# A change to a kernel

A Trainium2 kernel in Tile. Each change is traced through the code before it is run; then its result is given, and at the end why.

## The inputs

From the reference program:

~~~python
D_MODEL = 1024
BATCH = 1
SEQ = 1024
DEPTH = 2
HEAD_DIM = 64
D_ATTN = D_MODEL // 2
ATTN_HEADS = D_ATTN // HEAD_DIM
Q_BLOCK = 128
D_CONV = D_MODEL // 4
CONV_K = 3
D_POOL = D_MODEL // 4
POOL_WINDOWS = (2, 4, 8, 16)
POOL_GROUPS = len(POOL_WINDOWS)
POOL_GROUP_DIM = D_POOL // POOL_GROUPS
POOL_OUT_DIM = D_MODEL // POOL_GROUPS
N_BRANCHES = 3
D_FF = -(-8 * D_MODEL // (3 * 256)) * 256
EPS = 1e-6
IN_SIZES = (D_ATTN, D_ATTN, D_ATTN, ATTN_HEADS, D_CONV, D_CONV, D_CONV, D_POOL, N_BRANCHES * D_MODEL)
D_IN = sum(IN_SIZES)
IN_SPLITS = tuple(int(v) for v in np.cumsum(IN_SIZES)[:-1])
kernel_name = "fox_conv_pool_gated_hybrid"
_drawn_inputs = setup_inputs
def setup_inputs(seed: int = 0) -> dict:
    key = jax.random.key(seed)
    ks = jax.random.split(key, 16)
    nrm = lambda k, shape, fan_in: jax.random.normal(k, shape, jnp.float32) * (fan_in ** -0.5)
    return {
        "x": jax.random.normal(ks[0], (BATCH, SEQ, D_MODEL), jnp.float32),
        "norm_mix_g": 1.0 + 0.02 * jax.random.normal(ks[1], (DEPTH, D_MODEL), jnp.float32),
        "w_in": nrm(ks[2], (DEPTH, D_MODEL, D_IN), D_MODEL),
        "forget_b": jax.random.uniform(ks[3], (DEPTH, ATTN_HEADS), jnp.float32, 2.0, 5.0),
        "q_norm_g": 1.0 + 0.02 * jax.random.normal(ks[4], (DEPTH, HEAD_DIM), jnp.float32),
        "k_norm_g": 1.0 + 0.02 * jax.random.normal(ks[5], (DEPTH, HEAD_DIM), jnp.float32),
        "w_attn_out": nrm(ks[6], (DEPTH, D_ATTN, D_MODEL), D_ATTN),
        "conv_w": nrm(ks[7], (DEPTH, CONV_K, D_CONV), CONV_K),
        "w_conv_out": nrm(ks[8], (DEPTH, D_CONV, D_MODEL), D_CONV),
        "pool_w": nrm(ks[9], (DEPTH, POOL_GROUPS, POOL_GROUP_DIM, POOL_OUT_DIM), POOL_GROUP_DIM),
        "pool_scale": 1.0 + 0.1 * jax.random.normal(ks[10], (DEPTH, D_MODEL), jnp.float32),
        "w_o": nrm(ks[11], (DEPTH, D_MODEL, D_MODEL), D_MODEL),
        "norm_ffn_g": 1.0 + 0.02 * jax.random.normal(ks[12], (DEPTH, D_MODEL), jnp.float32),
        "w_ffn_in": nrm(ks[13], (DEPTH, D_MODEL, 2 * D_FF), D_MODEL),
        "w_ffn_out": nrm(ks[14], (DEPTH, D_FF, D_MODEL), D_FF),
    }
def setup_inputs(seed=0):
    import zlib
    import numpy as np
    out = dict(_drawn_inputs(seed))
    spreads = {}
    factors = {'q_norm_g': 8.0, 'k_norm_g': 8.0, 'norm_ffn_g': 3.173}
    for name, (base, spread) in spreads.items():
        noise = np.random.default_rng([zlib.crc32(name.encode()), seed]).standard_normal(out[name].shape)
        drawn = base * np.exp(spread * noise) if base else spread * noise
        out[name] = __import__('jax').numpy.asarray(drawn.astype(out[name].dtype))
    for name, factor in factors.items():
        out[name] = (out[name] * factor).astype(out[name].dtype)
    return out
~~~

## The kernel

This version passes the check below. Parts that the changes do not touch are left out, as marked.

~~~python
from collections import deque
from contextlib import ExitStack
import concourse.bass as bass
import concourse.tile as tile
from concourse import mybir
from concourse._compat import with_exitstack
from concourse.masks import make_identity
F32 = mybir.dt.float32
F32R = mybir.dt.float32r
AF = mybir.ActivationFunctionType
ALU = mybir.AluOpType
PSUM = bass.MemoryType.PSUM
DRAM = bass.MemoryType.DRAM
P = 128
S = 1024
D = 1024
KT = D // P
NH = 2
HN = S // NH
L = 2
HEADS = 8
HD = 64
PAIRS = HEADS // 2
DIN = 5640
OFF_Q, OFF_K, OFF_V, OFF_F = 0, 512, 1024, 1536
OFF_CX, OFF_CB, OFF_CC, OFF_PX, OFF_G = 1544, 1800, 2056, 2312, 2568
DFF = 2816
FB = DFF // P
EPS = 1e-6
NEG = -1.0e30
GROUPS = [(0, 2), (2, 4), (6, 4), (10, 4), (14, 4), (18, 4)]
LOOK = 2
FINE = 4
GATES = (2, 3, 3, 3, 4)
class Unit:
    def __init__(self, specs, run, fine=1):
        self.specs = specs
        self.fine = fine
        self.run = run
@with_exitstack
def trunk_kernel(ctx: ExitStack, tc: tile.TileContext, x, norm_mix_g, w_in, forget_b, q_norm_g, k_norm_g,
                 w_attn_out, conv_w, w_conv_out, pool_w, pool_scale, w_o, norm_ffn_g, w_ffn_in, w_ffn_out, out):
    nc = tc.nc
    V, A, G, T = nc.vector, nc.scalar, nc.gpsimd, nc.tensor
    const = ctx.enter_context(tc.tile_pool(name="const", bufs=1))
    dr = ctx.enter_context(tc.tile_pool(name="dr", bufs=1, space=DRAM))
    ps = ctx.enter_context(tc.tile_pool(name="ps", bufs=1, space=PSUM))
    idf = const.tile([P, P], F32, name="idf")
    make_identity(nc, idf)
    idr = const.tile([P, P], F32R, name="idr")
    V.tensor_copy(out=idr, in_=idf)
    cst = ExitStack()
    sp_ = cst.enter_context(tc.tile_pool(name="cst", bufs=1))
    stage = sp_.tile([P, P], F32, name="stage")
    maskr = const.tile([P, P], F32R, name="maskr")
    G.memset(stage, 0.0)
    G.affine_select(out=stage, in_=stage, pattern=[[-1, P]], compare_op=ALU.is_ge, fill=NEG, base=0,
                    channel_multiplier=1)
    V.tensor_copy(out=maskr, in_=stage)
    stage1 = sp_.tile([P, P], F32, name="stage1")
    G.memset(stage1, 1.0)
    ones = const.tile([P, P], F32R, name="ones")
    V.tensor_copy(out=ones, in_=stage1)
    stage2 = sp_.tile([P, P], F32, name="stage2")
# ... lines 65 to 67 left out
    bones = const.tile([P, P], F32R, name="bones")
    V.tensor_copy(out=bones, in_=stage2)
    eps8 = const.tile([P, 1], F32, name="eps8")
    G.memset(eps8, EPS * D / P)
    def columns(src, n, name):
        t = const.tile([P, L, n], F32, name=name)
        nc.sync.dma_start(out=t, in_=src.rearrange("l (k p) -> p l k", p=P))
        return t
    x_first = True
    gm = const.tile([P, L, KT], F32, name="gm")
    gf = const.tile([P, L, KT], F32, name="gf")
    psc = const.tile([P, L, KT], F32, name="psc")
    cw = const.tile([P, L, 3, 2], F32, name="cw")
    gq = const.tile([P, L], F32, name="gq")
    gk = const.tile([P, L], F32, name="gk")
    fb = const.tile([HEADS, L], F32, name="fb")
    G.dma_start(out=gm, in_=norm_mix_g.rearrange("l (k p) -> p l k", p=P))
    for e in range(2):
        G.dma_start(out=gq[e * HD:(e + 1) * HD, :], in_=q_norm_g.rearrange("l p -> p l"))
        G.dma_start(out=gk[e * HD:(e + 1) * HD, :], in_=k_norm_g.rearrange("l p -> p l"))
    G.dma_start(out=fb, in_=forget_b.rearrange("l p -> p l"))
    G.dma_start(out=gf, in_=norm_ffn_g.rearrange("l (k p) -> p l k", p=P))
    G.dma_start(out=psc, in_=pool_scale.rearrange("l (k p) -> p l k", p=P))
    for l in range(L):
        G.dma_start(out=cw[:, l], in_=conv_w[l].rearrange("j (c p) -> p j c", p=P))
    gqs = const.tile([P, L], F32, name="gqs")
    V.tensor_scalar(out=gqs, in0=gq, scalar1=HD ** -0.5, scalar2=None, op0=ALU.mult)
    rw = const.tile([P, 2], F32, name="rw")
    icnt = const.tile([P, 2, 16], F32, name="icnt")
    for g in range(4):
        w = 2 << g
        rows = slice((g % 2) * HD, (g % 2 + 1) * HD)
        G.memset(rw[rows, g // 2:g // 2 + 1], 1.0 / w)
        G.memset(icnt[rows, g // 2, :], 1.0 / w)
        for c in range(w - 1):
            G.memset(icnt[rows, g // 2, c:c + 1], 1.0 / (c + 1))
    cst.close()
    wp = ctx.enter_context(tc.tile_pool(name="wp", bufs=4))
    hp = ctx.enter_context(tc.tile_pool(name="hp", bufs=1))
    xs = {}
    def xspill(m, n, src):
        t = dr.tile([P, HN], F32, tag=f"xs{m}{n}", name=f"xs{m}{n}")
        G.dma_start(out=t, in_=src)
        xs[m, n] = t
    plan = deque()
    loaded = deque()
    def load(spec, pool=None, tag="w", size=1024):
        pool, bufs = (wp, 3) if pool is None else (pool, 1)
        src, shape = spec[0:2]
        copies = spec[2] if len(spec) > 2 else 1
        cnt = shape[0] * shape[1]
        raw = wp.tile([P, 1024], F32, tag="wr", name="wr", bufs=2)
        rv = raw[:, 0:cnt]
        step_ = P // copies
        for c in range(copies):
            nc.sync.dma_start(out=rv[c * step_:(c + 1) * step_].rearrange("p (a b) -> p a b", b=shape[-1]), in_=src)
        hi = pool.tile([P, size], F32R, tag=tag + "h", name=tag + "h", bufs=bufs)
        lo = pool.tile([P, size], F32R, tag=tag + "l", name=tag + "l", bufs=bufs)
        A.copy(out=hi[:, 0:cnt], in_=rv)
        V.tensor_tensor(out=lo[:, 0:cnt], in0=rv, in1=hi[:, 0:cnt].bitcast(F32), op=ALU.subtract)
        view = lambda t: t[:, 0:cnt].rearrange("p (a b) -> p a b", b=shape[-1])
        return view(hi), view(lo)
    def load_f(spec):
        src, shape = spec
        raw = wp.tile([P, 1024], F32, tag="wr", name="wr", bufs=2)
        rv = raw[:, 0:KT * HEADS].rearrange("p (a b) -> p a b", b=HEADS)
        nc.sync.dma_start(out=rv, in_=src)
        hi = wp.tile([P, 1024], F32R, tag="wh", name="wh", bufs=3)
        hv = hi.rearrange("p (a b) -> p a b", b=P)
        V.memset(hi.bitcast(F32), 0.0)
        V.tensor_copy(out=hv[:, :, 0:HEADS], in_=rv)
        V.tensor_tensor(out=hv[:, :, 32:32 + HEADS], in0=rv, in1=hv[:, :, 0:HEADS].bitcast(F32), op=ALU.subtract)
        return hv, None
    def prefetch():
        pending = sum(len(u.specs) for u in plan if u in loaded_w)
        for u in plan:
            if u in loaded_w:
                continue
            if pending and pending + len(u.specs) > LOOK:
                break
            loaded_w[u] = [load_f(s) if s[1] == "f" else load(s) for s in u.specs]
            pending += len(u.specs)
    loaded_w = {}
    current = [None]
    def step():
        while True:
            if current[0] is None:
                if not plan:
                    return False
                u = plan[0]
                if u not in loaded_w:
                    prefetch()
                w = loaded_w.pop(u)
                plan.popleft()
                prefetch()
                current[0] = u.run(w)
            try:
                next(current[0])
                run_later()
                return True
            except StopIteration:
                current[0] = None
    later = []
    def defer(fn, steps=3):
        later.append([steps, fn])
    def run_later(all_=False):
        for e in list(later):
            e[0] -= 1
            if e[0] <= 0 or all_:
                later.remove(e)
                e[1]()
    def drain():
        while step():
            pass
        while later:
            run_later(True)
    def wspec(src, rows, c0, cols):
        return (src[rows[0]:rows[1], c0:c0 + cols].rearrange("(k p) m -> p k m", p=P), ((rows[1] - rows[0]) // P, cols))
    wide_tags = ["d0", "d1", "d2", "pv", "qk", "pt", "qk", "pt"]
    dense_tags = [wide_tags]
    dense_at = [0]
    def dbank():
        tags = dense_tags[0]
        t = tags[dense_at[0] % len(tags)]
        dense_at[0] += 1
        return ps.tile([P, HN], F32, tag=t, name="dps", bufs=2 if t in ("qk", "pt") else 1)
    def mm3(dst, ws, rs, start=True, stop=True):
        n = len(ws)
        for k in range(n):
            (wh, wl), (rh, rl) = ws[k], rs[k]
            T.matmul(dst, lhsT=wh, rhs=rh, start=start and k == 0, stop=False)
            T.matmul(dst, lhsT=wh, rhs=rl, start=False, stop=False)
            T.matmul(dst, lhsT=wl, rhs=rh, start=False, stop=stop and k == n - 1)
    def hilo(hi, lo, src, eng=None):
        A.copy(out=hi, in_=src)
        V.tensor_tensor(out=lo, in0=src, in1=hi.bitcast(F32), op=ALU.subtract)
    def rsqrt_rep(pool, psum, inv_n, ytag, ttag):
        y = pool.tile([P, HN], F32, tag=ytag, name="ry")
        t = pool.tile([P, HN], F32, tag=ttag, name="rt")
        A.activation(out=y, in_=psum, func=AF.Ln, scale=inv_n)
        A.activation(out=y, in_=y, func=AF.Exp, scale=-0.5)
        A.activation(out=t, in_=y, func=AF.Square)
        V.scalar_tensor_tensor(out=t, in0=psum, scalar=-0.5 * inv_n, in1=t, op0=ALU.mult, op1=ALU.mult)
        V.scalar_tensor_tensor(out=y, in0=t, scalar=1.5, in1=y, op0=ALU.add, op1=ALU.mult)
        return y
    h = {}
    acc = {}
    def square_acc(pool, m, n, src):
        if m == 0:
            acc[n] = pool.tile([P, HN], F32, tag=f"acc{n}", name=f"acc{n}")
            A.activation(out=acc[n], in_=src, func=AF.Square)
        else:
            t = pool.tile([P, HN], F32, tag="sq", name="sq", bufs=2)
            A.activation(out=t, in_=src, func=AF.Square)
            V.tensor_tensor(out=acc[n], in0=acc[n], in1=t, op=ALU.add)
    def norm(pool, n, xt, g, spill):
        sh = pool.tile([P, HN], F32R, tag="sh", name="sh")
        sl = pool.tile([P, HN], F32R, tag="sl", name="sl")
        A.activation(out=sh, in_=acc[n], func=AF.Identity, bias=eps8[:, 0:1])
        V.scalar_tensor_tensor(out=sl, in0=acc[n], scalar=eps8[:, 0:1], in1=sh.bitcast(F32), op0=ALU.add,
                               op1=ALU.subtract)
        pss = dbank()
        T.matmul(pss, lhsT=ones, rhs=sh, start=True, stop=False)
        T.matmul(pss, lhsT=ones, rhs=sl, start=False, stop=True)
        r = rsqrt_rep(pool, pss, 1.0 / D, "ny", "nt")
        for k in range(KT):
            hf = pool.tile([P, HN], F32, tag="hf", name="hf", bufs=2)
            V.scalar_tensor_tensor(out=hf, in0=xt[k, n], scalar=g[:, k:k + 1], in1=r, op0=ALU.mult, op1=ALU.mult)
            hh = hp.tile([P, HN], F32R, tag=f"hh{k}{n}", name=f"hh{k}{n}")
            hl = hp.tile([P, HN], F32R, tag=f"hl{k}{n}", name=f"hl{k}{n}")
            hilo(hh, hl, hf)
            h[k, n] = (hh, hl)
            if spill:
                xspill(k, n, xt[k, n])
    def rhs_h(n):
        return [h[k, n] for k in range(KT)]
    def proj_unit(spec, evac, order=None):
        def run(w):
            wh, wl = w[0]
            for n in range(NH):
                b = dbank()
                rh = rhs_h(n)
                kf = KT // FINE
                for f in range(FINE):
                    mm3(b, [(wh[:, k, :], wl[:, k, :]) for k in range(f * kf, (f + 1) * kf)], rh[f * kf:(f + 1) * kf],
                        start=f == 0, stop=f == FINE - 1)
                    if f < FINE - 1:
                        yield
                evac(n, b)
                yield
        return Unit([spec], run, FINE)
    def merged_units(units):
        def run(w):
            gens, at = [], 0
            for u in units:
                gens.append(u.run(w[at:at + len(u.specs)]))
                at += len(u.specs)
            for n in range(NH):
                for u, g in zip(units, gens):
                    for _ in range(u.fine):
                        next(g)
                        yield
        return Unit([s for u in units for s in u.specs], run)
    stack = ExitStack()
    xp = stack.enter_context(tc.tile_pool(name="xp", bufs=1))
    def xtile(m, n):
        return xp.tile([P, HN], F32, tag=f"x{m}{n}", name=f"x{m}{n}")
    for n in range(NH):
        xin = [xp.tile([P, D], F32, tag="xin", name="xin", bufs=8) for i in range(4)]
        vs = xp.tile([P, 4], F32, tag="vs", name="vs", bufs=2)
        ys = xp.tile([P, 4], F32, tag="ys", name="ys", bufs=2)
        ts = xp.tile([P, 4], F32, tag="ts", name="ts", bufs=2)
        for i in range(4):
            nc.sync.dma_start(out=xin[i], in_=x[0, (n * 4 + i) * P:(n * 4 + i + 1) * P, :])
            junk = xp.tile([P, D], F32, tag="junk", name="junk", bufs=2)
            A.activation(out=junk, in_=xin[i], func=AF.Square, accum_out=vs[:, i:i + 1])
        V.tensor_scalar(out=vs, in0=vs, scalar1=1.0 / D, scalar2=EPS, op0=ALU.mult, op1=ALU.add)
        A.activation(out=ys, in_=vs, func=AF.Ln)
        A.activation(out=ys, in_=ys, func=AF.Exp, scale=-0.5)
        V.tensor_tensor(out=ts, in0=ys, in1=ys, op=ALU.mult)
        V.scalar_tensor_tensor(out=ts, in0=vs, scalar=-0.5, in1=ts, op0=ALU.mult, op1=ALU.mult)
        V.scalar_tensor_tensor(out=ys, in0=ts, scalar=1.5, in1=ys, op0=ALU.add, op1=ALU.mult)
        for i in range(4):
            V.tensor_scalar(out=xin[i], in0=xin[i], scalar1=ys[:, i:i + 1], scalar2=None, op0=ALU.mult)
        for m in range(KT):
            b = dbank()
            for i in range(4):
                T.transpose(b[:, i * P:(i + 1) * P], xin[i][:, m * P:(m + 1) * P], idf)
            hh = hp.tile([P, HN], F32R, tag=f"hh{m}{n}", name=f"hh{m}{n}")
            hl = hp.tile([P, HN], F32R, tag=f"hl{m}{n}", name=f"hl{m}{n}")
            g = gm[:, 0, m:m + 1]
            A.activation(out=hh, in_=b, func=AF.Identity, scale=g)
            V.scalar_tensor_tensor(out=hl, in0=b, scalar=g, in1=hh.bitcast(F32), op0=ALU.mult, op1=ALU.subtract)
            h[m, n] = (hh, hl)
    for l in range(L):
        stack.close()
        stack = ExitStack()
        ap = stack.enter_context(tc.tile_pool(name=f"ap{l}", bufs=1))
        dense_tags[0] = ["d0", "d1", "pv", "qk", "pt", "qk", "pt"]
        win = w_in[l]
        adr = {}
        tgate, spilled = {}, set()
        negc_dram = dr.tile([HEADS, S], F32, tag="negc", name="negc")
        sp = ap.tile([HEADS, S], F32, tag="lg", name="sp", bufs=3)
        def f_evac(n, b):
            cols = slice(n * HN, (n + 1) * HN)
            z = ap.tile([HEADS, HN], F32, tag="t0", name="z", bufs=2)
            e = ap.tile([HEADS, HN], F32, tag="t1", name="e")
            u = ap.tile([HEADS, HN], F32, tag="t2", name="u")
            ln = ap.tile([HEADS, HN], F32, tag="t3", name="ln")
            A.copy(out=z, in_=b[32:32 + HEADS, :])
            V.scalar_tensor_tensor(out=z, in0=b[0:HEADS, :], scalar=fb[:, l:l + 1], in1=z, op0=ALU.add, op1=ALU.add)
            V.scalar_tensor_tensor(out=e, in0=z, scalar=-1.0, in1=z, op0=ALU.mult, op1=ALU.min)
            A.activation(out=e, in_=e, func=AF.Exp)
            V.tensor_scalar(out=u, in0=e, scalar1=1.0, scalar2=None, op0=ALU.add)
            A.activation(out=ln, in_=u, func=AF.Ln)
            V.scalar_tensor_tensor(out=u, in0=u, scalar=-1.0, in1=e, op0=ALU.add, op1=ALU.subtract)
            V.tensor_tensor(out=ln, in0=ln, in1=u, op=ALU.subtract)
            V.tensor_scalar(out=z, in0=z, scalar1=-1.0, scalar2=0.0, op0=ALU.mult, op1=ALU.max)
            V.tensor_tensor(out=z, in0=z, in1=ln, op=ALU.add)
            V.tensor_tensor_scan(out=sp[:, cols], data0=z, data1=z,
                                 initial=0.0 if n == 0 else sp[:, n * HN - 1:n * HN], op0=ALU.add, op1=ALU.bypass)
            G.dma_start(out=negc_dram[:, cols], in_=sp[:, cols])
        def f_run(w):
            hv, _ = w[0]
            for n in range(NH):
                b = dbank()
                for k in range(KT):
                    T.matmul(b, lhsT=hv[:, k, :], rhs=h[k, n][0], start=k == 0, stop=False)
                    T.matmul(b, lhsT=hv[:, k, :], rhs=h[k, n][1], start=False, stop=k == KT - 1)
                f_evac(n, b)
                yield
        f_unit = Unit([(win[:, OFF_F:OFF_F + HEADS].rearrange("(k p) m -> p k m", p=P), "f")], f_run)
        heads = {}
        def pair_tiles(p):
            d = {}
            for nm in ("ka", "kb", "kl", "va", "vb"):
                d[nm] = ap.tile([P, S], F32R, tag=nm, name=f"{nm}{p}", bufs=2)
            heads[p] = d
        def qk_evac(p, which):
            def evac(n, b):
                if which == "q" and n == 0:
                    pair_tiles(p)
                qf = ap.tile([P, HN], F32, tag="t0", name="qf", bufs=2)
                A.copy(out=qf, in_=b)
                sq = ap.tile([P, HN], F32, tag="t1", name="qsq")
                A.activation(out=sq, in_=b, func=AF.Square)
                sh = ap.tile([P, HN], F32R, tag="t2", name="qsh")
                sl = ap.tile([P, HN], F32R, tag="t3", name="qsl")
                V.tensor_scalar(out=sh, in0=sq, scalar1=EPS, scalar2=None, op0=ALU.add)
                V.scalar_tensor_tensor(out=sl, in0=sq, scalar=EPS, in1=sh.bitcast(F32), op0=ALU.add, op1=ALU.subtract)
                defer(lambda: scale_qk(p, which, n, qf, sh, sl))
            return evac
        def scale_qk(p, which, n, qf, sh, sl):
            d = heads[p]
            cols = slice(n * HN, (n + 1) * HN)
            pss = ps.tile([P, HN], F32, tag="d2", name="pss")
            T.matmul(pss, lhsT=bones, rhs=sh, start=True, stop=False)
            T.matmul(pss, lhsT=bones, rhs=sl, start=False, stop=True)
            r = rsqrt_rep(ap, pss, 1.0 / HD, "t2", "t1")
            gcol = (gqs if which == "q" else gk)[:, l:l + 1]
            V.scalar_tensor_tensor(out=qf, in0=qf, scalar=gcol, in1=r, op0=ALU.mult, op1=ALU.mult)
            lo, hi = slice(0, HD), slice(HD, P)
            if which == "q":
                qa = ap.tile([P, HN], F32R, tag="qa", name="qa", bufs=3)
                qb = ap.tile([P, HN], F32R, tag="qb", name="qb", bufs=3)
                A.copy(out=qa[lo], in_=qf[lo])
                A.copy(out=qb[hi], in_=qf[hi])
                V.tensor_tensor(out=qa[hi], in0=qf[lo], in1=qa[lo].bitcast(F32), op=ALU.subtract)
                V.tensor_tensor(out=qb[lo], in0=qf[hi], in1=qb[hi].bitcast(F32), op=ALU.subtract)
                d["qa", n], d["qb", n] = qa, qb
            else:
                A.copy(out=d["ka"][lo, cols], in_=qf[lo])
                A.copy(out=d["kb"][hi, cols], in_=qf[hi])
                A.copy(out=d["ka"][hi, cols], in_=qf[lo])
                A.copy(out=d["kb"][lo, cols], in_=qf[hi])
                V.tensor_tensor(out=d["kl"][lo, cols], in0=qf[lo], in1=d["ka"][lo, cols].bitcast(F32),
                                op=ALU.subtract)
                V.tensor_tensor(out=d["kl"][hi, cols], in0=qf[hi], in1=d["kb"][hi, cols].bitcast(F32),
                                op=ALU.subtract)
        def v_evac(p):
            def evac(n, b):
                vf = ap.tile([P, HN], F32, tag="t0", name="vf", bufs=2)
                A.copy(out=vf, in_=b)
                defer(lambda: turn_v(p, n, vf), 2)
            return evac
        def turn_v(p, n, vf):
            d = heads[p]
            tb = ps.tile([P, HN], F32, tag="d2", name="vtp")
            for j in range(4):
                T.transpose(tb[:, j * P:(j + 1) * P], vf[:, j * P:(j + 1) * P], idf)
            tv = tb.rearrange("p (j e c) -> p j e c", j=4, e=2)
            for e, nm in enumerate(("va", "vb")):
                dv = d[nm].rearrange("p (j c) -> p j c", c=P)[:, n * 4:(n + 1) * 4, :]
                A.copy(out=dv[:, :, 0:HD], in_=tv[:, :, e, :])
                V.tensor_tensor(out=dv[:, :, HD:P], in0=tv[:, :, e, :], in1=dv[:, :, 0:HD].bitcast(F32),
                                op=ALU.subtract)
        def qkv_units(p):
            return [proj_unit(wspec(win, (0, D), OFF_Q + p * P, P), qk_evac(p, "q")),
                    proj_unit(wspec(win, (0, D), OFF_K + p * P, P), qk_evac(p, "k")),
                    proj_unit(wspec(win, (0, D), OFF_V + p * P, P), v_evac(p))]
        def gate_evac(br, m, pool, bufs, spill):
            def evac(n, b):
                t = pool().tile([P, HN], F32, tag="tg", name="tg", bufs=bufs)
                A.activation(out=t, in_=b, func=AF.Tanh, scale=0.5)
                if spill:
                    td = dr.tile([P, HN], F32, tag=f"td{br}{m}{n}", name="td")
                    G.dma_start(out=td, in_=t)
                    spilled.add((br, m, n))
                    t = td
                tgate[br, m, n] = t
            return evac
        def gate_unit(bm, pool=lambda: ap, bufs=1, spill=True):
            br, m = bm
            return proj_unit(wspec(win, (0, D), OFF_G + br * D + m * P, P), gate_evac(br, m, pool, bufs, spill))
# ... lines 423 to 425 left out
        def load_negc(p):
            for c in range(NH):
                for e in range(2):
                    hrow = negc_dram[2 * p + e:2 * p + e + 1, :]
                    t = ap.tile([P, HN], F32, tag="negcb", name="negcb", bufs=6)
                    nc.sync.dma_start(out=t, in_=hrow[:, c * HN:(c + 1) * HN].broadcast_to([P, HN]))
                    negc[p, e, c] = t
        def chunks(i):
            n_s = (i + 1) * P
            return [(c, c * HN, min(n_s, (c + 1) * HN)) for c in range(-(-n_s // HN))]
        def scores(ch):
# ... lines 437 to 442 left out
            lg = ap.tile([P, S], F32, tag="lg", name="lg", bufs=3)
            mx = ap.tile([P, 4], F32, tag="mx", name="mx", bufs=4)
            for c, c0, c1 in chunks(i):
                qk = ps.tile([P, HN], F32, tag="qk", name="qk", bufs=2)
# ... lines 447 to 462 left out
        def turn(ch, lg):
            p, i, e = ch
            res = []
            for c, c0, c1 in chunks(i):
                n = (c1 - c0) // P
                pt = ps.tile([P, HN], F32, tag="pt", name="pt", bufs=2)
                for j in range(n):
                    T.transpose(pt[:, j * P:(j + 1) * P], lg[:, c0 + j * P:c0 + (j + 1) * P], idf)
                pp = ap.tile([P, 4, 2, P], F32R, tag="pp", name="pp", bufs=3)
# ... lines 472 to 476 left out
        def values(ch, pps):
            p, i, e = ch
            vs = heads[p]["va" if e == 0 else "vb"]
            if e == 0:
                pvs[p, i] = ps.tile([P, 2, 2, P], F32, tag="pv", name="pv")
            pv = pvs[p, i]
            for c, c0, c1 in chunks(i):
                for j in range(c0 // P, c1 // P):
                    T.matmul(pv[:, e], lhsT=vs[:, j * P:(j + 1) * P], rhs=pps[c][:, j - c0 // P], start=j == 0, stop=j == i)
            if e == 0:
                return
            n = i // 4
            if i % 4 == 0:
                afs[p, n] = ap.tile([P, HN], F32, tag="af", name="af")
            af = afs[p, n]
            tmp = ap.tile([HD, 2, 2, P], F32, tag="tmpv", name="tmpv")
            A.copy(out=tmp, in_=pv[HD:P])
            V.tensor_tensor(out=tmp, in0=pv[0:HD], in1=tmp, op=ALU.add)
            for ee in range(2):
                V.tensor_tensor(out=af[ee * HD:(ee + 1) * HD, i % 4 * P:(i % 4 + 1) * P], in0=tmp[:, ee, 0],
                                in1=tmp[:, ee, 1], op=ALU.add)
            if i % 4 == 3:
                at = ap.tile([P, 2, HN], F32R, tag="at", name="at")
                hilo(at[:, 0, :], at[:, 1, :], af)
                adr[p, n] = dr.tile([P, 2, HN], F32R, tag=f"ad{p}{n}", name="ad")
                G.dma_start(out=adr[p, n], in_=at)
        gates = deque((br, m) for br in range(3) for m in range(KT))
        def some_gates(n, **kw):
            return [gate_unit(gates.popleft(), **kw) for _ in range(n)]
        u0 = qkv_units(0)
        first = merged_units([f_unit] + u0[0:2])
        if l == 0:
            plan.append(first)
        else:
            next_first.run = first.run
        plan.append(u0[2])
        plan.extend(some_gates(GATES[0]))
        drain()
        dense_tags[0] = ["d0", "d1"]
        chain = [(p, i, e) for p in range(PAIRS) for i in range(S // P) for e in range(2)]
        total = sum(3 * (i + 2) for i in range(S // P)) * 2
        lgs, pps = {}, {}
        quota = [0.0, 0]
        def fill(ch):
            quota[0] += per_pair * (ch[1] + 2) / total
            while quota[1] < round(quota[0]):
                step()
                quota[1] += 1
        per_pair = 0
        for k in range(len(chain) + 2):
            if k < len(chain):
                ch = chain[k]
                if ch[1] == 0 and ch[2] == 0:
# ... lines 530 to 532 left out
                    if p < PAIRS - 1:
                        q, k_, v = qkv_units(p + 1)
                        us = [q, us[0], k_, us[1], v] + us[2:]
                    plan.extend(us)
                    per_pair = FINE * NH * len(us)
                    quota[:] = [0.0, 0]
# ... lines 539 to 550 left out
        dense_tags[0] = wide_tags
        stack.close()
        stack = ExitStack()
        up_ = stack.enter_context(tc.tile_pool(name=f"up{l}", bufs=1))
        bp = stack.enter_context(tc.tile_pool(name=f"bp{l}", bufs=1))
        cstack = ExitStack()
        cp = cstack.enter_context(tc.tile_pool(name=f"cp{l}", bufs=1))
        a_rhs = {}
        for n in range(NH):
            for p in range(PAIRS):
                t = bp.tile([P, 2, HN], F32R, tag=f"a{p}{n}", name="art")
                G.dma_start(out=t, in_=adr[p, n])
                a_rhs[p, n] = (t[:, 0, :], t[:, 1, :])
        PADW = 16
        def wide(at, name):
            return cp.tile([P, PADW + S], F32, tag=f"c{at}", name=name)
        cu = {}
        cc_t, z_t, cv_t = {}, {}, {}
        def cc_evac(c):
            def evac(n, b):
                if n == 0:
                    cc_t[c] = wide(0, "cc")
                A.copy(out=cc_t[c][:, n * HN:(n + 1) * HN], in_=b)
            return evac
        def cx_evac(c):
            def evac(n, b):
                if n == 0:
                    z_t[c] = wide(1, "z")
                    cv_t[c] = wide(2, "cv")
                    V.memset(z_t[c][:, 0:2], 0.0)
                z, cv = z_t[c], cv_t[c][:, n * HN:(n + 1) * HN]
                o = n * HN
                V.tensor_tensor(out=z[:, 2 + o:2 + o + HN], in0=b, in1=cc_t[c][:, o:o + HN], op=ALU.mult)
                V.tensor_scalar(out=cv, in0=z[:, o:o + HN], scalar1=cw[:, l, 0, c:c + 1], scalar2=None, op0=ALU.mult)
                for j in (1, 2):
                    V.scalar_tensor_tensor(out=cv, in0=z[:, o + j:o + j + HN], scalar=cw[:, l, j, c:c + 1], in1=cv,
                                           op0=ALU.mult, op1=ALU.add)
            return evac
        def cb_evac(c):
            def evac(n, b):
                cv = cv_t[c][:, n * HN:(n + 1) * HN]
                V.tensor_tensor(out=cv, in0=b, in1=cv, op=ALU.mult)
                uh = up_.tile([P, HN], F32R, tag=f"cuh{c}{n}", name="cuh")
                ul = up_.tile([P, HN], F32R, tag=f"cul{c}{n}", name="cul")
                hilo(uh, ul, cv)
                cu[c, n] = (uh, ul)
            return evac
        px_t, pd = {}, {}
        def px_evac(c):
            def evac(n, b):
                if n == 0:
                    px_t[c] = wide(3, "px")
                    V.memset(px_t[c][:, 0:PADW], 0.0)
                A.copy(out=px_t[c][:, PADW + n * HN:PADW + (n + 1) * HN], in_=b)
                if n == 1:
                    sa = wide(4, "sa")
                    sb = wide(5, "sb")
                    V.memset(sa[:, 0:PADW], 0.0)
                    V.memset(sb[:, 0:PADW], 0.0)
                    px = px_t[c]
                    def shift_add(dst, src, sh, rows=slice(0, P)):
                        V.tensor_tensor(out=dst[rows, PADW:], in0=src[rows, PADW:], in1=src[rows, PADW - sh:-sh],
                                        op=ALU.add)
                    up = slice(HD, P)
                    shift_add(sa, px, 1)
                    if c == 0:
                        shift_add(sb, sa, 2, up)
                        res = ((slice(0, HD), sa), (up, sb))
                    else:
                        shift_add(sb, sa, 2)
                        shift_add(sa, sb, 4)
                        shift_add(sb, sa, 8, up)
                        res = ((slice(0, HD), sa), (up, sb))
                    for rows, s in res:
                        V.tensor_tensor(out=s[rows, PADW:PADW + 16], in0=s[rows, PADW:PADW + 16],
                                        in1=icnt[rows, c, :], op=ALU.mult)
                        V.tensor_tensor(out=s[rows, PADW:PADW + 16], in0=s[rows, PADW:PADW + 16],
                                        in1=px[rows, PADW:PADW + 16], op=ALU.subtract)
                        V.scalar_tensor_tensor(out=s[rows, PADW + 16:], in0=s[rows, PADW + 16:],
                                               scalar=rw[rows, c:c + 1], in1=px[rows, PADW + 16:], op0=ALU.mult,
                                               op1=ALU.subtract)
                    for nn in range(NH):
                        sc = slice(PADW + nn * HN, PADW + (nn + 1) * HN)
                        for e, (rows, s) in enumerate(res):
                            t = up_.tile([P, HN], F32R, tag=f"pd{2 * c + e}{nn}", name="pd")
                            orows = up if e == 0 else slice(0, HD)
                            A.copy(out=t[rows], in_=s[rows, sc])
                            V.tensor_tensor(out=t[orows], in0=s[rows, sc], in1=t[rows].bitcast(F32), op=ALU.subtract)
                            pd[2 * c + e, nn] = t
# ... lines 640 to 647 left out
        gp = stack.enter_context(tc.tile_pool(name=f"gp{l}", bufs=1))
        plan.extend(some_gates(len(gates) - 4, pool=lambda: gp, bufs=8))
        plan.extend(some_gates(4, pool=lambda: gp, bufs=8, spill=False))
        def get_t(br, m, n):
            t = tgate[br, m, n]
            if (br, m, n) in spilled:
                s = gp.tile([P, HN], F32, tag="tin", name="tin", bufs=4)
                nc.sync.dma_start(out=s, in_=t)
                return s
            return t
        mg = {}
        side = {}
        def merge_unit(mm):
            specs = [wspec(w_attn_out[l], (0, 512), mm * 2 * P, 2 * P)]
            def run(w):
                wh, wl = w[0]
                if mm % 2 == 0:
                    mh = mm // 2
                    side["c"] = load(wspec(w_conv_out[l], (0, 256), mh * 4 * P, 4 * P), gp, "wc")
                    src = pool_w[l, 2 * mh:2 * mh + 2].rearrange("g c d -> c g d")
                    side["p"] = load((src, (2, 256), 2), gp, "wq", 512)
                (ch, cl), (qh, ql) = side["c"], side["p"]
                for m in (2 * mm, 2 * mm + 1):
                    g = m // 2
                    c2 = slice(m % 2 * P, (m % 2 + 1) * P)
                    c4 = slice(m % 4 * P, (m % 4 + 1) * P)
                    rows = slice((g % 2) * HD, (g % 2 + 1) * HD)
                    for n in range(NH):
                        ts = [get_t(br, m, n) for br in range(3)]
                        ba, bc, bq = dbank(), dbank(), dbank()
                        mm3(ba, [(wh[:, k, c2], wl[:, k, c2]) for k in range(PAIRS)], [a_rhs[k, n] for k in range(PAIRS)])
                        mm3(bc, [(ch[:, k, c4], cl[:, k, c4]) for k in range(2)], [cu[k, n] for k in range(2)])
                        T.matmul(bq, lhsT=qh[:, g % 2, c2], rhs=pd[g, n], start=True, stop=False)
                        T.matmul(bq, lhsT=ql[rows, g % 2, c2], rhs=pd[g, n][rows], start=False, stop=True)
                        sums = []
                        for t, b in zip(ts, (ba, bc, bq)):
                            r = gp.tile([P, HN], F32, tag="mt", name="mt", bufs=4)
                            V.scalar_tensor_tensor(out=r, in0=t, scalar=1.0, in1=b, op0=ALU.add, op1=ALU.mult)
                            sums.append(r)
                        s = sums[0]
                        V.tensor_tensor(out=s, in0=s, in1=sums[1], op=ALU.add)
                        V.scalar_tensor_tensor(out=s, in0=sums[2], scalar=psc[:, l, m:m + 1], in1=s, op0=ALU.mult,
                                               op1=ALU.add)
                        hi = hp.tile([P, HN], F32R, tag=f"hh{m}{n}", name="mgh")
                        lo = hp.tile([P, HN], F32R, tag=f"hl{m}{n}", name="mgl")
                        A.activation(out=hi, in_=s, func=AF.Copy, scale=0.5)
                        V.scalar_tensor_tensor(out=lo, in0=s, scalar=0.5, in1=hi.bitcast(F32), op0=ALU.mult,
                                               op1=ALU.subtract)
                        mg[m, n] = (hi, lo)
                        yield
            return Unit(specs, run)
        for mm in range(4):
            plan.append(merge_unit(mm))
        drain()
        stack.close()
        stack = ExitStack()
        xp = stack.enter_context(tc.tile_pool(name=f"xp{l}", bufs=1))
        tp = stack.enter_context(tc.tile_pool(name=f"tp{l}", bufs=1))
        dense_tags[0] = ["d0", "d1", "d2", "pv", "pt", "pt"]
        xt = {}
        def wo_unit(m, n):
            def run(w):
                wh, wl = w[0]
                xo = tp.tile([P, HN], F32, tag="w0", name="xo", bufs=4)
                if l == 0:
                    xb = tp.tile([P, 4, P], F32, tag="w0", name="xb", bufs=4)
                    nc.sync.dma_start(out=xb, in_=x[0, n * HN:(n + 1) * HN, m * P:(m + 1) * P].rearrange(
                        "(i p) d -> p i d", p=P))
                    xb_ps = ps.tile([P, HN], F32, tag="qk", name="xb_ps", bufs=2)
                    for i in range(4):
                        T.transpose(xb_ps[:, i * P:(i + 1) * P], xb[:, i, :], idf)
                    A.copy(out=xo, in_=xb_ps)
                else:
                    nc.sync.dma_start(out=xo, in_=xs[m, n])
                b = dbank()
                mm3(b, [(wh[:, k, :], wl[:, k, :]) for k in range(KT)], [mg[k, n] for k in range(KT)])
                xt[m, n] = xtile(m, n)
                V.tensor_tensor(out=xt[m, n], in0=b, in1=xo, op=ALU.add)
                square_acc(tp, m, n, xt[m, n])
                yield
            return Unit([wspec(w_o[l], (0, D), m * P, P)], run)
        wfi, wfo = w_ffn_in[l], w_ffn_out[l]
        act = {}
        sil = {}
        def gt_evac(j):
            def evac(n, b):
                sil[n] = tp.tile([P, HN], F32, tag="w0", name="sil", bufs=4)
                A.activation(out=sil[n], in_=b, func=AF.Silu)
                sil[j, n] = sil[n]
            return evac
        def up_evac(j):
            def evac(n, b):
                s = sil[j, n]
                V.tensor_tensor(out=s, in0=b, in1=s, op=ALU.mult)
                ah = tp.tile([P, HN], F32R, tag="ah", name="ah", bufs=10)
                al = tp.tile([P, HN], F32R, tag="al", name="al", bufs=10)
                hilo(ah, al, s)
                act[j, n] = (ah, al)
            return evac
        def ff_units(j):
            return [proj_unit(wspec(wfi, (0, D), j * P, P), gt_evac(j)),
                    proj_unit(wspec(wfi, (0, D), DFF + j * P, P), up_evac(j))]
        def ffo_unit(j0, nj, m0, nm, halves, last):
            def run(w):
                wh, wl = w[0]
                for n in halves:
                    for m in range(m0, m0 + nm):
                        b = dbank()
                        c = slice((m - m0) * P, (m - m0 + 1) * P)
                        mm3(b, [(wh[:, k, c], wl[:, k, c]) for k in range(nj)], [act[j0 + k, n] for k in range(nj)])
                        V.tensor_tensor(out=xt[m, n], in0=b, in1=xt[m, n], op=ALU.add)
                        if last and l < L - 1:
                            square_acc(tp, m, n, xt[m, n])
                        if last and l == L - 1:
                            out_tile(m, n)
                        yield
            return Unit([wspec(wfo, (j0 * P, (j0 + nj) * P), m0 * P, nm * P)], run)
        def out_tile(m, n):
            if m % 2:
                return
            return
        for n in range(NH):
            for m in range(KT):
                plan.append(wo_unit(m, n))
        for m in range(KT):
            step()
        norm(tp, 0, xt, gf[:, l], False)
        for m in range(KT):
            step()
        norm(tp, 1, xt, gf[:, l], False)
        u0 = ff_units(0)
        u1 = ff_units(1)
        plan.append(merged_units([u0[0], u0[1], u1[0]]))
        plan.append(u1[1])
        for gi, (j0, nj) in enumerate(GROUPS):
            if gi + 1 < len(GROUPS):
                plan.extend(ff_units(GROUPS[gi + 1][0]))
                nm = 8 // nj
                for m0 in range(0, KT, min(nm, 4) if nj == 2 else 2):
                    plan.append(ffo_unit(j0, nj, m0, 4 if nj == 2 else 2, range(NH), False))
                for j in range(GROUPS[gi + 1][0] + 1, sum(GROUPS[gi + 1])):
                    plan.extend(ff_units(j))
        drain()
        j0, nj = GROUPS[-1]
        for n in range(NH):
            for m0 in range(0, KT, 2):
                plan.append(ffo_unit(j0, nj, m0, 2, (n,), True))
        if l < L - 1:
            wn = w_in[l + 1]
            next_first = Unit([(wn[:, OFF_F:OFF_F + HEADS].rearrange("(k p) m -> p k m", p=P), "f")]
                              + [wspec(wn, (0, D), c, P) for c in (OFF_Q, OFF_K)], None)
            plan.append(next_first)
        for n in range(NH):
            for m in range(KT):
                step()
            if l < L - 1:
                norm(tp, n, xt, gm[:, l + 1], True)
            else:
                for i in range(4):
                    for mh in range(2):
                        ob = tp.tile([P, HN], F32, tag="w0", name="ob", bufs=4)
# ... lines 809 to 811 left out
                        A.copy(out=ob, in_=b)
                        nc.sync.dma_start(out=out[0, (n * 4 + i) * P:(n * 4 + i + 1) * P, mh * HN:(mh + 1) * HN], in_=ob)
    stack.close()
_INS = ["x", "norm_mix_g", "w_in", "forget_b", "q_norm_g", "k_norm_g", "w_attn_out", "conv_w", "w_conv_out", "pool_w",
        "pool_scale", "w_o", "norm_ffn_g", "w_ffn_in", "w_ffn_out"]
_OUTS = [((1, S, D), "float32")]
def kernel(**inputs):
# ... lines 819 to 822 left out
    from concourse.bass_utils import run_bass_kernel_spmd as _run
    nc = _bacc.Bacc("TRN2", target_bir_lowering=False, num_devices=1)
    arrays, args = {}, []
    for name in _INS:
        a = _np.ascontiguousarray(inputs[name])
        arrays[f"in_{name}_dram"] = a
        args.append(nc.dram_tensor(f"in_{name}_dram", a.shape, _mybir.dt.from_np(a.dtype), kind="ExternalInput").ap())
    for i, (shape, dtype) in enumerate(_OUTS):
        dt = _mybir.dt.from_np(_np.dtype(dtype))
        args.append(nc.dram_tensor(f"out_{i}_dram", shape, dt, kind="ExternalOutput").ap())
# ... lines 833 to 838 left out
~~~

## The check

Each version is built for the chip and then run in the instruction-level simulator with its race detector on. The run must end, and the outputs must be finite and agree with the reference within bounds. A version can fail by a data race, a semaphore race, a deadlock, NaN or inf, wrong values, a read of memory that it has not written, or a refusal by the build. The simulator fills memory that was never written with NaN and refuses most reads of bytes that still belong to an earlier tile. Tile gives a tile its slot at its first write; tiles of one tag take their slots in the order in which the code first writes them, while other ready work may be reordered; a deadlock over slots is found when the kernel is built. The race detector takes semaphore waits and drains, with what follows from them, as order. Queue order serves between TensorE's matmuls and transposes, except in the row-tile case below; on another engine it does not order a compute instruction's write after an earlier compute instruction's read, whatever the distance. It also counts as data races, when nothing orders them, two engines on one PSUM bank and 32-partition quadrant, reads included; two matmuls from different row tiles of one tiling mode into one bank and quadrant; and two Pool instructions in which different Q7 cores both read or both write the same 16 partitions, the cores being counted from each operand's start partition. A wait on an engine's compute instruction covers its earlier compute instructions. Most reads of SBUF or PSUM bytes last written under another tensor's name are refused, padding included.

## Change 1, to the kernel above

~~~diff
--- before.py
+++ after.py
@@ -31,6 +31,7 @@
 GROUPS = [(0, 2), (2, 4), (6, 4), (10, 4), (14, 4), (18, 4)]
 LOOK = 2
 FINE = 4
+QDEF = 5
 GATES = (2, 3, 3, 3, 4)
 class Unit:
     def __init__(self, specs, run, fine=1):
@@ -134,7 +135,7 @@
         nc.sync.dma_start(out=rv, in_=src)
         hi = wp.tile([P, 1024], F32R, tag="wh", name="wh", bufs=3)
         hv = hi.rearrange("p (a b) -> p a b", b=P)
-        V.memset(hi.bitcast(F32), 0.0)
+        G.memset(hi.bitcast(F32), 0.0)
         V.tensor_copy(out=hv[:, :, 0:HEADS], in_=rv)
         V.tensor_tensor(out=hv[:, :, 32:32 + HEADS], in0=rv, in1=hv[:, :, 0:HEADS].bitcast(F32), op=ALU.subtract)
         return hv, None
@@ -201,9 +202,7 @@
     def hilo(hi, lo, src, eng=None):
         A.copy(out=hi, in_=src)
         V.tensor_tensor(out=lo, in0=src, in1=hi.bitcast(F32), op=ALU.subtract)
-    def rsqrt_rep(pool, psum, inv_n, ytag, ttag):
-        y = pool.tile([P, HN], F32, tag=ytag, name="ry")
-        t = pool.tile([P, HN], F32, tag=ttag, name="rt")
+    def rsqrt_rep(y, t, psum, inv_n):
         A.activation(out=y, in_=psum, func=AF.Ln, scale=inv_n)
         A.activation(out=y, in_=y, func=AF.Exp, scale=-0.5)
         A.activation(out=t, in_=y, func=AF.Square)
@@ -219,7 +218,7 @@
         else:
             t = pool.tile([P, HN], F32, tag="sq", name="sq", bufs=2)
             A.activation(out=t, in_=src, func=AF.Square)
-            V.tensor_tensor(out=acc[n], in0=acc[n], in1=t, op=ALU.add)
+            G.tensor_tensor(out=acc[n], in0=acc[n], in1=t, op=ALU.add)
     def norm(pool, n, xt, g, spill):
         sh = pool.tile([P, HN], F32R, tag="sh", name="sh")
         sl = pool.tile([P, HN], F32R, tag="sl", name="sl")
@@ -229,7 +228,9 @@
         pss = dbank()
         T.matmul(pss, lhsT=ones, rhs=sh, start=True, stop=False)
         T.matmul(pss, lhsT=ones, rhs=sl, start=False, stop=True)
-        r = rsqrt_rep(pool, pss, 1.0 / D, "ny", "nt")
+        y = pool.tile([P, HN], F32, tag="ny", name="ny")
+        t = pool.tile([P, HN], F32, tag="nt", name="nt")
+        r = rsqrt_rep(y, t, pss, 1.0 / D)
         for k in range(KT):
             hf = pool.tile([P, HN], F32, tag="hf", name="hf", bufs=2)
             V.scalar_tensor_tensor(out=hf, in0=xt[k, n], scalar=g[:, k:k + 1], in1=r, op0=ALU.mult, op1=ALU.mult)
@@ -289,6 +290,7 @@
         V.scalar_tensor_tensor(out=ys, in0=ts, scalar=1.5, in1=ys, op0=ALU.add, op1=ALU.mult)
         for i in range(4):
             V.tensor_scalar(out=xin[i], in0=xin[i], scalar1=ys[:, i:i + 1], scalar2=None, op0=ALU.mult)
+        dense_tags[0] = ["d0", "d1", "d2", "pv", "qk", "pt", "qk", "pt"] if n == 0 else ["pv", "qk", "pt", "qk", "pt"]
         for m in range(KT):
             b = dbank()
             for i in range(4):
@@ -303,7 +305,7 @@
         stack.close()
         stack = ExitStack()
         ap = stack.enter_context(tc.tile_pool(name=f"ap{l}", bufs=1))
-        dense_tags[0] = ["d0", "d1", "pv", "qk", "pt", "qk", "pt"]
+        dense_tags[0] = ["d0", "d1"]
         win = w_in[l]
         adr = {}
         tgate, spilled = {}, set()
@@ -350,21 +352,31 @@
                     pair_tiles(p)
                 qf = ap.tile([P, HN], F32, tag="t0", name="qf", bufs=2)
                 A.copy(out=qf, in_=b)
-                sq = ap.tile([P, HN], F32, tag="t1", name="qsq")
+                if p == 0:
+                    big = ap.tile([P, S], F32, tag="lg", name="qbig", bufs=3)
+                    pair = ap.tile([P, 4, 2, P], F32R, tag="pp", name="qpair", bufs=3).rearrange("p a b c -> p (a b c)")
+                    sq, y, t = big[:, 0:HN], big[:, HN:S], big[:, 0:HN]
+                    sh, sl = pair[:, 0:HN], pair[:, HN:S]
+                else:
+                    sq = ap.tile([P, HN], F32, tag="t1", name="qsq")
+                    sh = ap.tile([P, HN], F32R, tag="t2", name="qsh")
+                    sl = ap.tile([P, HN], F32R, tag="t3", name="qsl")
+                    y = t = None
                 A.activation(out=sq, in_=b, func=AF.Square)
-                sh = ap.tile([P, HN], F32R, tag="t2", name="qsh")
-                sl = ap.tile([P, HN], F32R, tag="t3", name="qsl")
                 V.tensor_scalar(out=sh, in0=sq, scalar1=EPS, scalar2=None, op0=ALU.add)
                 V.scalar_tensor_tensor(out=sl, in0=sq, scalar=EPS, in1=sh.bitcast(F32), op0=ALU.add, op1=ALU.subtract)
-                defer(lambda: scale_qk(p, which, n, qf, sh, sl))
+                defer(lambda: scale_qk(p, which, n, qf, sh, sl, y, t), QDEF)
             return evac
-        def scale_qk(p, which, n, qf, sh, sl):
+        def scale_qk(p, which, n, qf, sh, sl, y, t):
             d = heads[p]
             cols = slice(n * HN, (n + 1) * HN)
             pss = ps.tile([P, HN], F32, tag="d2", name="pss")
             T.matmul(pss, lhsT=bones, rhs=sh, start=True, stop=False)
             T.matmul(pss, lhsT=bones, rhs=sl, start=False, stop=True)
-            r = rsqrt_rep(ap, pss, 1.0 / HD, "t2", "t1")
+            if y is None:
+                y = ap.tile([P, HN], F32, tag="t2", name="ry")
+                t = ap.tile([P, HN], F32, tag="t1", name="rt")
+            r = rsqrt_rep(y, t, pss, 1.0 / HD)
             gcol = (gqs if which == "q" else gk)[:, l:l + 1]
             V.scalar_tensor_tensor(out=qf, in0=qf, scalar=gcol, in1=r, op0=ALU.mult, op1=ALU.mult)
             lo, hi = slice(0, HD), slice(HD, P)
@@ -504,7 +516,7 @@
         def some_gates(n, **kw):
             return [gate_unit(gates.popleft(), **kw) for _ in range(n)]
         u0 = qkv_units(0)
-        first = merged_units([f_unit] + u0[0:2])
+        first = merged_units(u0[0:2] + [f_unit])
         if l == 0:
             plan.append(first)
         else:
@@ -708,9 +720,9 @@
         def wo_unit(m, n):
             def run(w):
                 wh, wl = w[0]
-                xo = tp.tile([P, HN], F32, tag="w0", name="xo", bufs=4)
+                xo = tp.tile([P, HN], F32, tag="al", name="xo", bufs=10)
                 if l == 0:
-                    xb = tp.tile([P, 4, P], F32, tag="w0", name="xb", bufs=4)
+                    xb = tp.tile([P, 4, P], F32, tag="ah", name="xb", bufs=10)
                     nc.sync.dma_start(out=xb, in_=x[0, n * HN:(n + 1) * HN, m * P:(m + 1) * P].rearrange(
                         "(i p) d -> p i d", p=P))
                     xb_ps = ps.tile([P, HN], F32, tag="qk", name="xb_ps", bufs=2)
@@ -794,8 +806,8 @@
                 plan.append(ffo_unit(j0, nj, m0, 2, (n,), True))
         if l < L - 1:
             wn = w_in[l + 1]
-            next_first = Unit([(wn[:, OFF_F:OFF_F + HEADS].rearrange("(k p) m -> p k m", p=P), "f")]
-                              + [wspec(wn, (0, D), c, P) for c in (OFF_Q, OFF_K)], None)
+            next_first = Unit([wspec(wn, (0, D), c, P) for c in (OFF_Q, OFF_K)]
+                              + [(wn[:, OFF_F:OFF_F + HEADS].rearrange("(k p) m -> p k m", p=P), "f")], None)
             plan.append(next_first)
         for n in range(NH):
             for m in range(KT):
~~~

### Trace

**Step 1. The hunks in order.**
- a. `QDEF = 5`: a new constant.
- b. `load_f`: the memset of `hi` (tag `wh`, SBUF) moves from V to G.
- c. `rsqrt_rep` takes `y` and `t` as arguments.
- d. `square_acc`: the add into `acc[n]` moves from V to G.
- e. `norm` allocates `ny` and `nt` itself.
- f. Prologue: `dense_tags` for n == 1 drops d0, d1, d2.
- g. Layer start: `dense_tags` becomes d0, d1.
- h. `qk_evac`: for p == 0 the scratch comes from tags `lg` and `pp` (3 slots each). For p > 0 it stays in t1, t2, t3 (1 slot each). The defer goes from 3 to 5 steps.
- i. `scale_qk`: for p > 0, `ry` (t2) and `rt` (t1) are allocated here.
- j. The merged unit's order becomes q, k, f.
- k. `wo_unit`: `xo` moves to tag `al`, `xb` to tag `ah`, 10 slots each.
- l. The `next_first` specs are reordered to q, k, f.

**Step 2. When a deferred call fires.** The evac runs inside `next(current[0])` and appends `[5, fn]`. `run_later()` of the same step lowers it to 4. Steps s+1 to s+4 give 3, 2, 1, 0, so `fn` runs at the end of step s+4, after that step's `next`.

With `FINE = 4`, `proj_unit` yields three times and then does the last `mm3`, `evac` and a yield: four steps per half. Evac n=0 is step 4 of the unit and evac n=1 is step 8. With QDEF = 5, `scale_qk(n=0)` is traced at the end of step 8, after evac n=1. The old value 3 fired at the end of step 6, before it.

**Step 3. Pairs p > 0, tags t1, t2, t3.** `q, k_, v = qkv_units(p + 1)` are plain `proj_unit`s driven by `step()` in `fill`. For p = 1, q, the code order is:
- Step 4: `qf0` (t0, 2 slots), `qsq0` (t1), `qsh0` (t2), `qsl0` (t3) are written.
- Step 8, evac n=1: `qf1` takes the second t0 slot. `qsq1` needs t1; `qsq0` was last read by the two V ops of step 4, so it is free. `V.tensor_scalar(out=sh, ...)` first writes `qsh1`, tag t2, in pool `ap` with `bufs=1`.
- End of step 8, `scale_qk(n=0)`: `T.matmul(pss, lhsT=bones, rhs=sh, ...)` reads `qsh0` and the next matmul reads `qsl0`. Then `ry0` (t2) and `rt0` (t1) are written.
- End of step 12, `scale_qk(n=1)`: `pss1` (d2, 1 slot) is written from `qsh1`.

Does `qsh1` alone block? It waits for the release of `qsh0`, which needs the bones matmul into `pss0`. That matmul needs only `qsh0` and the d2 slot, and ready work may be reordered, so this part resolves.

The t2 order of first writes is `qsh0`, `qsh1`, `ry0`, `ry1`. Following the waits:
- `A.activation(out=y, in_=psum, func=AF.Ln, ...)` writing `ry0` needs the one t2 slot, which `qsh1` holds.
- `qsh1` is released after its matmul into `pss1`.
- `pss1` is `ps.tile([P, HN], F32, tag="d2", name="pss")` in pool `ps` with `bufs=1`, so it needs `pss0` released.
- `pss0` is released after its readers, among them the `Ln` that writes `ry0`.

The cycle is `ry0` → `qsh1` → `pss1` → `pss0` → `ry0`. No reordering breaks it, since each link is a slot held by a tile whose last reader waits further round.

**Step 4. Could unprinted lines change the count?** The rest of the chain loop (lines 530 to 532 and 539 to 550) and parts of `scores` and `turn` are left out. The printed `run_later()` in `step` lowers the counter once per step, and evacs n=0 and n=1 of one unit are exactly four steps apart whatever `fill` interleaves. The only printed flush, `run_later(True)`, is in `drain`, after the plan is empty. The old code had the t2 order `qsh0`, `ry0`, `qsh1`, `ry1`, which has no cycle and is consistent with its passing. On the printed lines the cycle stands for p = 1, 2, 3, for q and for k.

**Step 5. Pair 0, the merged unit.** For n=0, the q evac is step 4, the k evac step 8 and f step 9 (`fine=1`). For n=1 they are steps 13, 17 and 18. The scales fire at steps 8, 12, 17 and 21.

t0 has 2 slots, and its order is `qf`(q0), `qf`(k0), `z`(f0), `qf`(q1), `qf`(k1), `z`(f1), `vf`. `z`(f0) waits for `qf`(q0), whose scale was traced at step 8. `qf`(q1) follows k0's scale at step 12. `qf`(k1) follows `z`(f0). `z`(f1) follows q1's scale at step 17. No cycle arises here.

The `lg` first writes are big(q0), big(k0), `sp` at step 9, big(q1), big(k1). `sp` lives until step 18, which leaves two slots. big(q1) takes q0's slot after its scale. big(k1) takes k0's. Both scales use only d2, `qa`/`qb` and the pair tiles, so they finish.

`pp` has four tiles over 3 slots, and the fourth waits only on q0's matmuls. Its size is 4·2·128 = 1024 elements, split 512 + 512, matching `HN` and `S`.

`t` aliases `sq`. `A.activation(out=t, in_=y, func=AF.Square)` depends on `y`, which depends on `pss`, which depends on `sl`, the last reader of `sq`, so the overwrite comes after the read. `y` is written by `Ln` before any read.

**Step 6. Banks (f, g).** With d0 and d1 alternating, each `b` is evacuated before the next-but-one `dbank()`, because the merged generators finish a half before the next begins. In the prologue, the n == 1 transposes rotate over pv, qk and pt, and each `b` is read by A and then V, with V's read depending on `hh`. d2 is out of the dense rotation during attention, so `pss` and `vtp` alone use it.

**Step 7. GpSimd moves (b, d).** `hi`, `acc[n]` and `t` are all SBUF, which matters because the Trainium skill's "GPSIMD Engine Reference" states that GpSimd has no PSUM access. All operands start at partition 0 and span 128 partitions, so each Q7 core touches only its own 16. The memset's successor `V.tensor_copy` writes the same tile from another engine, a write-after-write that Tile tracks on the tile. Whether the build accepts a G memset through the F32 view of an F32R tile, the Trainium skill does not say.

**Step 8. Tags `ah`/`al` (k) and specs (l).** `xo` is 512·4 = 2048 bytes and `xb` is 4·128·4 = 2048 bytes, equal to the `ah`/`al` tiles, with the same `bufs=10`, so no space grows. Each is fully written by DMA or `A.copy` before it is read, and released inside its unit. The `next_first` order q, k, f matches `merged_units(u0[0:2] + [f_unit])`. It holds three `wh` tiles on 3 slots, with the f load third.

**Step 9. Weighing.** Steps 5 to 8 close, apart from the open point on the G memset, which is only a possible refusal. Step 3 gives a slot cycle that holds on every schedule, first at the q projection of pair 1 in layer 0: `ry0` needs t2 held by `qsh1`, whose reader needs d2 held by `pss0`, whose reader is the write of `ry0`. The forecast is a deadlock over slots, found when the kernel is built.

Verdict before the run: it deadlocks (chance of passing: 5 in 100).

### Result

The version deadlocked.

~~~text
DeadlockException: Deadlock detected!
Tile ry_1055 (needed by I-1057, InstActivation from kernel.py::206) is waiting for a slot of tag 't2' of pool 'ap0' (bufs=1); all of that tag's slots are held by qsh_1047.
Tile pss_1144 (needed by I-1145, InstMatmult from kernel.py::374) is waiting for a slot of tag 'd2' of pool 'ps' (bufs=1); all of that tag's slots are held by pss_1052.
Tile qf_1293 (needed by I-1294, InstTensorCopy from kernel.py::354) is waiting for a slot of tag 't0' of pool 'ap0' (bufs=2); all of that tag's slots are held by qf_1044, qf_966.
Tile dps_1405 (needed by I-1406, InstMatmult from kernel.py::199) is waiting for a slot of tag 'd0' of pool 'ps' (bufs=1); all of that tag's slots are held by dps_1240.
Tile wh_1845 (needed by I-1847, InstTensorCopy from kernel.py::127) is waiting for a slot of tag 'wh' (without tag= or offset=, a tile's tag is its name) of pool 'wp' (bufs=3); all of that tag's slots are held by wh_1078, wh_1236, wh_1401.
Tile dps_1506 (needed by I-1507, InstMatmult from kernel.py::199) is waiting for a slot of tag 'd1' of pool 'ps' (bufs=1); all of that tag's slots are held by dps_1315.
Tile wr_1855 (needed by I-1856, InstDMACopy from kernel.py::124) is waiting for a slot of tag 'wr' (without tag= or offset=, a tile's tag is its name) of pool 'wp' (bufs=2); all of that tag's slots are held by wr_1843, wr_1849.
Tile negcb_2815 (needed by I-2816, InstDMACopy from kernel.py::443) is waiting for a slot of tag 'negcb' (without tag= or offset=, a tile's tag is its name) of pool 'ap0' (bufs=6); all of that tag's slots are held by negcb_1808, negcb_1810, negcb_1812, negcb_1814, negcb_2811, negcb_2813.
If the tiles on a line above must be live at the same time, raise bufs= for their tag or give some of them another tag.
  line 845, in kernel: with _tile.TileContext(nc) as tc:
~~~

## Trying a fix

Step 3 found this cycle: `ry_1055` waits for `t2`, held by `qsh_1047`, and `pss_1144` waits for `d2`, held by `pss_1052`. `QDEF = 5` set it off. The deferred scale must be traced before the second evacuation; one constant serves q and k of every pair.

~~~diff
--- before.py
+++ after.py
@@ -32,5 +32,5 @@
 LOOK = 2
 FINE = 4
-QDEF = 5
+QDEF = 4
 GATES = (2, 3, 3, 3, 4)
 class Unit:
~~~

Evacuations come at steps 4 and 8, so the scales now fire at steps 7 and 11. The `t2` order becomes `qsh0`, `ry0`, `qsh1`, `ry1`, and `ry0` needs no later tile. Pair 0 scales at steps 7, 11, 16 and 20, still after each evacuation and before its slots are wanted again. No space is added. The remaining risk is a fault that the deadlock hid, in the GpSimd moves or the retagged tiles; it seems small. Chance of passing: 85 in 100.

The patched version passed the check.

The run confirms that firing one step earlier removes the deadlock and that nothing behind it fails; the patched version was not run on a chip. The patch cures the fault and gives up one of the two added deferral steps. The cause's "must be traced before the second evacuation" is too strong: by the printed waits a second `t2` slot would also break the cycle, for 2048 bytes per partition; not run.

## Why change 1 failed

The stated rule for Tile decides the case: tiles of one tag are first written in the order in which the code writes them, whatever other work is reordered. Before the change the default `steps=3` fired the scale two steps after the evac, so `ry` of one half came before `qsh` of the next in the single-slot tag `t2`.

The cycle is found at build, and no schedule could meet these slot waits.

On a chip. The build stops while the instructions are being ordered, so no program exists and nothing reaches a chip.

The trace in hindsight. Step 3 decided it, on the count of step 2, and both hold. Step 4 rested on the left-out lines of the chain loop; the result shows that they do not break the cycle. Step 9 placed it at q of pair 1; the message gives pool `ap0` and the `ry`/`qsh` names of p > 0, but not the pair. The doubt of step 7 about the `G.memset` of `hi` is settled for the build and the check: the patched version keeps that line and passed.

To carry over. When the delay of a deferred call changes, recount which first writes of the tags that it reads or allocates now come before it, and compare them with the slots of each tag. Then list the first writes of each such tag in code order and follow each holder to its last reader.
